# A change to a kernel

A Trainium2 kernel in raw Bass. Each change is traced through the code before it is run; then its result is given, and at the end why.

## The inputs

From the reference program:

~~~python
D_MODEL = 1024
BATCH = 1
SEQ = 512
DEPTH = 1
HEAD_DIM = 64
ATTN_SCALE = HEAD_DIM ** -0.5
SWA_Q_HEADS = 8
SWA_KV_HEADS = 2
SWA_GROUP = SWA_Q_HEADS // SWA_KV_HEADS
SWA_WINDOW = 128
SWA_BLOCK = 128
MOBA_HEADS = 8
MOBA_BLOCK = 256
MOBA_TOPK = 3
MOBA_Q_CHUNK = 32
NUM_BUCKETS = 32
MAX_EXACT = NUM_BUCKETS // 2
MAX_DISTANCE = 2048
N_ATTN_HEADS = SWA_Q_HEADS + MOBA_HEADS
SWA_Q_W = SWA_Q_HEADS * HEAD_DIM
SWA_KV_W = SWA_KV_HEADS * HEAD_DIM
MOBA_W = MOBA_HEADS * HEAD_DIM
N_BRANCHES = 2
IN_WIDTHS = (SWA_Q_W, SWA_KV_W, SWA_KV_W, MOBA_W, MOBA_W, MOBA_W, D_MODEL, D_MODEL)
IN_TOTAL = SWA_Q_W + 2 * SWA_KV_W + 3 * MOBA_W + N_BRANCHES * D_MODEL
D_FF = 4 * D_MODEL
N_MOD = 6
RMS_EPS = 1e-6
DEPTH_2 = 2
N_EVEN = (DEPTH_2 + 1) // 2
N_ODD = DEPTH_2 // 2
MIX_W = D_MODEL
A_WIDTH = MIX_W // 2
A_GROUPS = 8
A_GDIM = A_WIDTH // A_GROUPS
CHUNK = 128
B_WIDTH = MIX_W // 2
B_HEADS = 8
B_HDIM = B_WIDTH // B_HEADS
QBLOCK = 128
C_HEADS = 4
C_V = MIX_W // C_HEADS
def setup_inputs(seed=0):
    out = dict(first_inputs(seed))
    for name, value in second_inputs(seed + 1).items():
        if name != "x":
            out[name + "_2"] = value
    return out
def setup_inputs(seed=0):
    import zlib
    import numpy as np
    out = dict(_drawn_inputs(seed))
    spreads = {}
    factors = {'norm1_g': 7.591,
     'norm2_g': 2.879,
     'attn_sinks': 64.0,
     'sg_ln_g_2': 4.029,
     'sg_ln_b_2': 8.0,
     'sb_q_norm_g_2': 6.675,
     'sb_k_norm_g_2': 6.704,
     'od_conv_b_2': 8.0,
     'od_i_b_2': 64.0,
     'od_out_norm_g_2': 3.662}
    for name, (base, spread) in spreads.items():
        noise = np.random.default_rng([zlib.crc32(name.encode()), seed]).standard_normal(out[name].shape)
        drawn = base * np.exp(spread * noise) if base else spread * noise
        out[name] = jnp.asarray(drawn.astype(out[name].dtype))
    for name, factor in factors.items():
        out[name] = (out[name] * factor).astype(out[name].dtype)
    return out
~~~

## The kernel

This version passes the check below. Parts that the changes do not touch are left out, as marked.

~~~python
import itertools
from contextlib import ExitStack
import numpy as np
import concourse.bass as bass
from concourse import mybir
P = 128
S = 512
KT = 8
F32 = mybir.dt.float32
F32R = mybir.dt.float32r
ALU = mybir.AluOpType
ACT = mybir.ActivationFunctionType
# ... lines 13 to 17 left out
ARENA_N = 16800
COLS = {}
_at = 0
for _name, _n in (("ada_b", 48), ("norm1", 8), ("norm2", 8), ("final", 8), ("mix0", 8), ("mix1", 8),
# ... lines 22 to 31 left out
FIRST = [("qa", n) for n in range(4)] + [("ka", 0), ("va", 0)]
# ... lines 33 to 49 left out
def chunk_plan():
    def columns(*ks):
        return [("ada", k + d) for k in ks for d in (8, 0)]
    plan = columns(0) + FIRST[:2] + columns(1) + FIRST[2:] + columns(2, 3, 4, 5, 6) + [("vb", 0)] + columns(7)
    plan += [("vb", c) for c in (1, 2, 3)]
    late = iter([("ada", j) for j in range(16, 48)])
# ... lines 56 to 62 left out
    def mlp(tag):
        out = []
        for b in range(4):
# ... lines 66 to 74 left out
            elif (tag, b - 1) in FAST:
# ... lines 76 to 91 left out
PLAN = chunk_plan()
PARK = [("ada", k + d) for k in range(1, 7) for d in (8, 0)]
PLACES = (6656, 7680, 8704, 9728, 10752, 11776, 0, 1024, 2560, 3584, 4608, 5632)
def quarter(key):
    return key[1] % 10 if key[0] in ("m0b", "m1b", "m2b") else None
def block_of(key):
    return key[0][:2], key[1] // (10 if key[0][2:] == "b" else 8)
def ring_plan():
    turn, free, fast = {}, {}, False
    at, used, last, tail = 0, [0] * NRAW, [None] * NRAW, 0
    for key in PLAN:
        q = quarter(key)
        if key in PARK or (q is not None and q < 6):
            if q == 5:
                free[key], last[NRAW - 1] = last[NRAW - 1], key
            continue
        if key[0][2:] == "i" and block_of(key) in FAST:
            fast = True
        elif key[0][:2] not in TAGS:
# ... lines 111 to 113 left out
        at = slot + 1
        free[key], last[slot] = last[slot], key
        used[slot] += 1
        turn[key] = (slot, used[slot])
    return turn, free
def split_plan():
    out = []
    for key in PLAN:
        if key[0] == "ada" or quarter(key) is not None:
            continue
        out.append(key)
        tag, blk = key[0][:2], key[1] // 8
        if key[0][2:] == "i" and (tag, blk) in FAST and key[1] % 8 == FF[7]:
# ... lines 127 to 129 left out
SPLITS = split_plan()
NO = {key: n for n, key in enumerate(SPLITS)}
ADAS = [key for key in PLAN if key[0] == "ada"]
# ... lines 133 to 135 left out
ADA_NO = {key: n for n, key in enumerate(ADAS)}
# ... lines 137 to 163 left out
EARLY_KEYS = [("m0i", FF[j]) for j in range(EARLY)]
# ... lines 165 to 214 left out
def build(nc, W, X, CV, PAR, CON, OH, BAND, LNG, LNB, SGB, SGW, RB, OUT):
    scr = nc.dram_tensor("bias_scratch", (16, 640), F32)
    with ExitStack() as ctx:
        def sb(name, shape, dt=F32):
            return ctx.enter_context(nc.sbuf_tensor(name, shape, dt))
        sem = Sems(lambda name: ctx.enter_context(nc.semaphore(name)))
        A, B = [[sb(f"R{b}{p}", [P, KT, S], F32R) for p in "hl"] for b in range(2)]
# ... lines 222 to 225 left out
        XT = sb("XT", [P, KT, S])
# ... lines 227 to 234 left out
        ARENA = sb("ARENA", [P, ARENA_N])
        HX = nc.alloc_sbuf_tensor_at("HX", [P, 6144], F32R, offset=nc.sbuf_base - 4 * ARENA_N)
        Z = [ARENA[:, 6144 + 1024 * n:7168 + 1024 * n] for n in range(4)]
        BP = [ARENA[:, 12288 + 1024 * n:13312 + 1024 * n] for n in range(4)]
        TX = [CSB[:], RAW[:, NRAW - 1, :]]
        PSB = [ctx.enter_context(nc.psum_tensor(f"ps{i}", [P, S], F32)) for i in range(8)]
        def ps(b, lo=0, hi=S):
            return PSB[b][:, lo:hi]
        def pc(name, j=0):
            return par[:, COLS[name][0] + j:COLS[name][0] + j + 1]
# ... lines 245 to 259 left out
        class Arena:
            def __init__(self):
                self.at = 0
            def take(self, *shape):
                n = 1
                for d in shape:
                    n *= d
                v = ARENA[:, self.at:self.at + n]
                self.at += n
                assert self.at <= ARENA_N, self.at
                if len(shape) == 2:
                    v = v.rearrange("p (a b) -> p a b", b=shape[1])
                return v
        ones1, ident = cc("ones")[:, 0:1], cc("ident")
        xs = ARENA[:, 2560:6656].rearrange("p (a b) -> p a b", b=S)
        nrs = NS[:, 7, 0:4]
        ar = Arena()
        QA, KA, QB, KB = ar.take(4, S), ar.take(1, S), ar.take(4, S), ar.take(4, S)
        VA, VB = ar.take(4, 128), ar.take(4, S)
        TR, ER, PT = ar.take(2, S), ar.take(3, 1280), ar.take(2, 1280)
        sm, nsk = ar.take(4, 32), ar.take(8)
        ERS = [ER[:, z, :] for z in range(3)] + [TMP[:].rearrange("p a b -> p (a b)")[:, 0:1280]]
        GB = Arena().take(8, S)
# ... lines 283 to 288 stand in the diff
        VG = ar.take(4, S)
        LG, LB = CSB[:, 0:512], CSB[:, 512:1024]
        SQ2 = CSB[:, 0:512]
        SW, SBT, st = ar.take(8, 128), ar.take(4, 128), ar.take(4, 16)
        ar.at = at0
        stay1, PTE = ar.take(1280), ar.take(2, 1280)
        ar.at = at0 + 3840
        TAKE, stay0, band, HNEG = ar.take(2, 1280), ar.take(1280), ar.take(512), ar.take(32)
        STAY = [stay0, stay1]
        QKE = [(QE if m % 2 == 0 else KE)[:, m // 2, :] for m in range(8)]
        ar = Arena()
        QK, VO, OG, NMB = ar.take(8, S), ar.take(16, 257), ar.take(2, S), ar.take(4, S)
        HTR = [ar.take(4, 256), CSB[:].rearrange("p (a b) -> p a b", b=256)]
        LI, FX = CSB[:, 0:512], CSB[:, 512:1024]
        T2, acol, emc, cs8 = ar.take(S), ar.take(16), ar.take(16), ar.take(2, 32)
        at0 = ar.at
        CT = ar.take(2, 516)
        ar.at = at0
        WR = ar.take(2, 1280)
        SHIFT = CSB[:, 512:512 + 128 * EARLY]
# ... lines 309 to 316 left out
        def mod_col(j):
            return mod[:, j:j + 1]
        def raw(key):
            if key in PARK:
                m = PARK.index(key)
                return ARENA[:, PLACES[m]:PLACES[m] + 1024], f"park{m // 2}", 32
            q = quarter(key)
            if q is not None and q < 6:
                return (BP[q] if q < 4 else TX[q - 4]), f"park{q}", 32 + 16 * (FB[block_of(key)] + 1)
            if key in TURN:
                slot, turn = TURN[key]
                return RAW[:, slot, :], f"raw{slot}", 16 * turn
            tag, blk, p, c = key[0][:2], key[1] // 14, key[1] % 14 // 2, key[1] % 2
            made = 8 * FB[tag, blk]
            name = PRODUCTS[p][1]
            if name in ("B11", "B22", "B21"):
                return raw((tag + "b", 10 * blk + {"B11": 0, "B22": 8, "B21": 6}[name] + c))
            if name == "T2":
                return TX[c], "tadd", made + 3 + c
            if name == "T3":
                return BP[c], "tadd", made + 5 + c
            if name == "T1":
                return BP[2 + c], "tadd", made + 1 + c
            return TX[c], "tadd", made + 7 + c
# ... lines 341 to 358 left out
        def sync(e):
            for i in range(len(PLAN)):
                key = PLAN[i]
                if i == 2:
                    for k in range(0, KT, 2):
                        e.dma_start(XT[:, k:k + 2, :].rearrange("p k s -> p (k s)"),
                                    X[:, S * k:S * k + 2 * S]).then_inc(sem[f"d_x{k}"], 16)
                (tag, blk), q = block_of(key), quarter(key)
                if q is not None and q < 5 and (tag, blk - 1) in FAST:
                    e.wait_ge(sem["w_lo"], split_of(tag, blk - 1, (3, 4, 5)[q // 2], q % 2) + 1)
                elif q == 0 and tag == "m1":
                    e.wait_ge(sem["u_lo"], 4)
                    e.wait_ge(sem["o_lo"], 12)
                elif q == 0 and tag == "m0":
                    e.wait_ge(sem["br_lo"], 8)
                elif q == 4 and tag == "m0":
                    e.wait_ge(sem["shift"], 4)
                elif q == 0:
                    e.wait_ge(sem["ol"], 8)
                before = BEFORE.get(key)
                if before is not None:
                    if before[0] == "ada":
                        e.wait_ge(sem["ada"], ADA_NO[before] + 1)
                    elif quarter(before) == 5:
                        e.wait_ge(sem["w_lo"], split_of(*block_of(before), 5, 1) + 1)
                    elif quarter(before) in (6, 7):
                        e.wait_ge(sem["tadd"], 8 * FB[block_of(before)] + 1 + quarter(before))
                    elif quarter(before) is not None:
# ... lines 387 to 391 left out
                if key == PARK[8]:
                    e.wait_ge(sem["ss"], 1)
                dst, there, _ = raw(key)
                e.dma_start(dst, W[i]).then_inc(sem[there], 16)
# ... lines 396 to 404 left out
        free = {}
        def tensor(e):
            def open_bank(b):
                for name, v in free.pop(b, ()):
                    e.wait_ge(sem[name], v)
# ... lines 410 to 413 left out
            def gemm(jobs, x, ready=None, mid=None, mid_at=5, ks=range(KT)):
                for at, k in enumerate(ks):
                    if at == mid_at and mid is not None:
                        mid()
                    for key, b, after in jobs:
                        n = NO[key]
# ... lines 420 to 426 left out
                        t = three(b, WH[:, s, w], WL[:, s, w], x[0][:, k, :], x[1][:, k, :], at == 0, at == KT - 1)
                        if at == KT - 1:
                            t.then_inc(sem["mm"])
                for key, b, after in jobs:
                    free[b] = (after,)
            def vgemm_part(tag, c0, c, x, banks, after):
# ... lines 433 to 435 left out
                for tt, b in enumerate(banks):
                    if c == 0:
                        open_bank(b)
                    for kk in range(2):
                        k = 2 * c + kk
                        last = k == KT - 1
# ... lines 442 to 448 left out
                        elif last:
# ... lines 450 to 452 left out
            def token_sums(sq, c0, first=True, last=True):
                for tt in range(4):
                    t = e.matmul(PSB[6][:, c0 + tt:c0 + tt + 1], sq[:, 128 * tt:128 * tt + 128], ones1,
# ... lines 456 to 459 left out
                    t = e.transpose(ps(b, 128 * tt, 128 * tt + 128), spread_col(cols[:, tt:tt + 1], P), ident)
                t.then_inc(sem[done])
            def sums(i):
                e.wait_ge(sem["ssq"], SSQ[i + 1])
                open_bank(6)
                token_sums(SQ, 0).then_inc(sem["ss"])
                free[6] = (("rs", RS[i] + 1),)
            def sums_wide(i):
                e.wait_ge(sem["ssq"], SSQ[i + 1])
                open_bank(7)
                e.matmul(ps(7), cc("ones"), SQ[:], start=True, stop=True).then_inc(sem["ss"])
                free[7] = (("sqrt", NORM[i] + 1),)
            def bring(i):
                e.wait_ge(sem["rs"], RS[i] + 2)
                open_bank(7)
                spread(NS[:, i, 0:4], 7, "spr")
                free[7] = (("rb", BRING[i]),)
            def condition():
                e.wait_ge(sem["cs"], 1)
                e.wait_ge(sem["d_c"], 16)
# ... lines 480 to 485 stand in the diff
            def norm_start():
                e.wait_ge(sem["d_con"], 16)
                for at, times in ((2, 2), (3, 2), (4, 2), (5, 2), (6, 1)):
                    e.wait_ge(sem["ssq"], at)
# ... lines 490 to 503 stand in the diff
                    for n in ns:
# ... lines 505 to 510 stand in the diff
                            t.then_inc(sem["mm"])
                            free[n] = (("qkv", n + 1),)
                for ns in ((0, 1), (2,), (3,), (4,), (5,)):
                    part(ns, 0)
                    part(ns, 1)
                for k in range(2, 7):
                    part(range(6), k)
                part((0, 1, 2), 7)
                part((3, 4, 5), 7)
                vgemm_part("vb", 0, 0, A, VBANKS, ("tok", 0))
                e.wait_ge(sem["d_oh"], 48)
                for n, (lo, hi) in enumerate(((0, 512), (512, 640))):
                    open_bank(2 + n)
                    e.matmul(PSB[2 + n][0:16, 0:hi - lo], rbt[0:32, :], oh[0:32, lo:hi],
                             start=True, stop=True).then_inc(sem["vb_ps"])
                    free[2 + n] = (("vb_sb", n + 1),)
                vgemm_part("vb", 0, 1, A, VBANKS, ("tok", 0))
                e.wait_ge(sem["qkv"], 6)
# ... lines 529 to 535 stand in the diff
                kind, c = heads(j)[0], j % 4
                b, c0, w, _ = score_at(j, e_, i)
                q, k = (QA[:, c, :], KA[:, 0, :]) if kind == "s" else (QB[:, c, :], KB[:, c, :])
                k0 = max(0, 128 * (i - 1)) if kind == "s" else 0
                r = slice(64 * e_, 64 * e_ + 64)
                e.matmul(ps(b, c0, c0 + w), q[r, 128 * i:128 * i + 128], k[r, k0:k0 + w],
                         start=True, stop=True).then_inc(sem["qk"])
            def scores(j):
                if j == 0:
                    e.wait_ge(sem["qkv"], 5)
                if j >= 4:
                    e.wait_ge(sem["side"], j + 1)
                if j < 4:
                    for i in range(4):
                        if i % 2 == 0:
                            open_bank(2 + i // 2)
                            open_bank(4 + i // 2)
                        score(j, 0, i)
                        score(j, 1, i)
                else:
                    for b in (2, 4):
# ... lines 557 to 576 left out
                        for jj in range(1 if i == 0 else 2):
                            c0 = SPT[i] - (0 if half == 0 else SPT[2]) + 128 * jj
                            t = e.transpose(ps(b, c0, c0 + 128), E[:, 256 * i + 128 * jj:256 * i + 128 * jj + 128],
                                            ident)
                    t.then_inc(sem["tr"])
                    free[b] = (("ptA", turned(j) + m + 1),)
            def turn_moba(j):
                groups = [(2, ((0, 0),)), (3, ((0, 1), (0, 3))), (4, ((1, 0),)), (5, ((1, 1), (1, 3))),
                          (7, ((0, 2), (1, 2)))]
                for m, (b, parts) in enumerate(groups):
                    open_bank(b)
                    c0 = 0
                    for e_, jb in parts:
                        for i in range(jb, 4):
                            at = MOFF[i] + 128 * jb
                            t = e.transpose(ps(b, c0, c0 + 128), ERS[2 * (j % 2) + e_][:, at:at + 128], ident)
                            c0 += 128
                    t.then_inc(sem["tr"])
                    free[b] = (("ptA", turned(j) + m + 1),)
            def values(j):
# ... lines 597 to 603 stand in the diff
                if kind == "s":
                    for i in range(4):
                        js = [0] if i == 0 else [i - 1, i]
                        for m, jb in enumerate(js):
                            for e_ in range(2):
                                at = SPT[i] + 128 * m
                                t = e.matmul(PSB[6][64 * e_:64 * e_ + 64, 128 * i:128 * i + 128],
                                             VA[:, jb, 64 * e_:64 * e_ + 64], PT[:, e_, at:at + 128],
                                             start=(m == 0), stop=(m == len(js) - 1))
                else:
                    for jb in range(4):
                        for e_, h in enumerate(hs):
                            t = e.matmul(PSB[6][64 * e_:64 * e_ + 64, 128 * jb:512], VB[:, jb, 64 * h:64 * h + 64],
                                         PT[:, e_, MPT[jb]:MPT[jb] + WID[jb]], start=(jb == 0), stop=(jb == 3))
                t.then_inc(sem["pv"])
                free[6] = (("o_lo", j + 1),)
            def gb(n):
                gemm([(("gb", n), n % 2 if n < 2 else WIDE[n % 4], ("gb", n + 1))], A)
            def attention():
                e.wait_ge(sem["d_con2"], 32)
# ... lines 624 to 644 left out
            def merge():
# ... lines 646 to 659 left out
                for n in range(0, 8):
                    if n == 0:
                        gemm([(("wo", j), WIDE[j], ("res_x", RES["wo"] + j + 1)) for j in range(2)], A, lambda k: ("br_lo", k + 1))
                    elif n > 1:
                        gemm([(("wo", n), WIDE[n % 4], ("res_x", RES["wo"] + n + 1))], A)
            def shift_rows():
                e.wait_ge(sem["w_lo"], NO[EARLY_KEYS[-1]] + 1)
                open_bank(0)
                for j in range(EARLY):
                    src = raw(EARLY_KEYS[j])[0]
                    for k in range(KT):
                        g = k % 4
                        t = e.matmul(PSB[0][32 * g:32 * g + 32, 128 * j:128 * j + 128], spread_col(mod_col(24 + k), 32),
                                     src[:, 128 * k:128 * k + 128], start=(k < 4), stop=(k > 3))
                t.then_inc(sem["shift"])
                free[0] = (("shift", 2),)
            def shift_columns():
                e.wait_ge(sem["shift"], 2)
                open_bank(1)
                for j in range(EARLY):
                    t = e.matmul(PSB[1][:, j:j + 1], SHIFT[:, 128 * j:128 * j + 128], ones1, start=True, stop=True)
# ... lines 681 to 689 left out
            def product(tag, blk, p):
# ... lines 691 to 697 left out
                for c in range(2):
# ... lines 699 to 702 left out
                    for tt, b in enumerate(banks):
# ... lines 704 to 717 left out
                        elif c == 1:
                            t.then_inc(sem["pt"])
                for tt, b in enumerate(banks):
                    if not kept:
                        free[b] = (read_done((tag, blk), p, tt),)
                    elif ends:
# ... lines 724 to 746 left out
            def fast_block(tag, blk, x, ready, norm):
                def job(c):
                    return (tag + "i", 8 * blk + FF[c]), in_bank(tag, blk, c), ("mlp_rr", count(tag, 8 * blk + c))
                for c in range(8):
                    if (tag, blk) == ("m0", 0) and c < EARLY:
# ... lines 752 to 754 left out
                        elif c == 1:
                            shift_columns()
                    elif (tag, blk, c) == ("m0", 0, EARLY):
                        gemm([job(c)], x, lambda k: ("h2_lo", k + 1))
                    elif blk == 0 and c == 0:
                        gemm([job(0), job(1)], x, ready, lambda: token_norm(tag, norm), 3)
                    elif blk or c > 1:
# ... lines 762 to 784 left out
            def head_norm(c):
                b = 2 if c else 7
                open_bank(b)
                for m in (2 * c, 2 * c + 1):
                    e.wait_ge(sem["hsq"], m + 1)
                    for tt in range(4):
                        t = e.matmul(PSB[b][:, 8 * m + 2 * tt:8 * m + 2 * tt + 2],
# ... lines 792 to 803 left out
            def spatial():
                e.wait_ge(sem["sw"], 1)
                for gp in range(4):
                    b = WIDE[(2 + gp) % 4]
                    open_bank(b)
                    for tt in range(4):
                        e.wait_ge(sem["ln2"], 4 * tt + 4)
                        for g in (2 * gp, 2 * gp + 1):
                            r0 = 64 * (g % 2)
                            t = e.matmul(PSB[b][r0:r0 + 64, 128 * tt:128 * tt + 128], VG[:, tt, 64 * g:64 * g + 64],
# ... lines 814 to 853 left out
            def st_values(m):
# ... lines 855 to 859 left out
                for jb in range(4):
                    for e_ in range(2):
                        h = 2 * m + e_
                        t = e.matmul(PSB[6][64 * e_:64 * e_ + 64, 128 * jb:512], VE[:, jb, 64 * h:64 * h + 64],
# ... lines 864 to 950 left out
            def gate_columns():
                e.wait_ge(sem["wgs"], 1)
                open_bank(2)
                for k in range(KT):
                    g, c0 = k % 4, COLS["wg"][0] + 32 * k
                    t = e.matmul(PSB[2][32 * g:32 * g + 32, :], par[:, c0:c0 + 32], XT[:, k, :],
# ... lines 957 to 965 left out
            def odd_out():
                def part(j, ks):
                    n, b = NO["owo", j], owo_bank(j)
                    s = n % NHL
                    for k in ks:
# ... lines 971 to 975 left out
                        t = three(b, WH[:, s, w], WL[:, s, w], G[0][:, k, :], G[1][:, k, :], k == 0, k == KT - 1)
                        if k == KT - 1:
# ... lines 978 to 986 left out
            def odd():
# ... lines 988 to 990 left out
                for o in range(2, 8):
# ... lines 992 to 994 left out
                    elif o == 3:
# ... lines 996 to 1002 left out
                for i in range(4):
                    for c0, src in ((0, LI), (16, FX)):
                        t = e.transpose(PSB[6][:, c0 + 4 * i:c0 + 4 * i + 4], src[0:4, 128 * i:128 * i + 128],
# ... lines 1006 to 1035 left out
        def scalar(e):
            his = iter(range(len(SPLITS)))
            def hi(times=1):
                for n in itertools.islice(his, times):
                    src, there, value = raw(SPLITS[n])
# ... lines 1041 to 1043 left out
                    e.activation(slot(n)[0], src, ACT.Copy).then_inc(sem["w_hi"])
# ... lines 1045 to 1055 left out
                e.wait_ge(sem["hsqrt"], 2 * c + 2)
                e.activation(HNEG[:, 8 * c:8 * c + 8], q, ACT.Copy, scale=-1.0).then_inc(sem["hneg"])
            def sqrt_wide(i):
                e.wait_ge(sem["ss"], NORM[i] + 1)
                e.activation(SQ[:], ps(7), ACT.Sqrt, scale=1.0 / 1024, bias=pc("eps")).then_inc(sem["sqrt"])
            def bring(i):
                e.wait_ge(sem["spr"], SPREAD[i])
                e.activation(SQ[:], ps(7), ACT.Copy).then_inc(sem["rb"])
            def square(i, k, x_done):
                e.wait_ge(sem[x_done[0]], x_done[1])
                if k == 0:
                    e.activation(SQ[:], XT[:, 0, :], ACT.Square).then_inc(sem["sq"])
                    return
                if k > 4:
                    e.wait_ge(sem["ssq"], SSQ[i] + k - 4)
                e.activation(TMP[:, k % 4, :], XT[:, k, :], ACT.Square).then_inc(sem["sq"])
            def fold(k, g, x_done, dst=F):
                e.wait_ge(sem[x_done[0]], x_done[1])
                e.activation(dst[0][:, k, :], XT[:, k, :], ACT.Identity, scale=g).then_inc(sem["fhi"])
            def gain(k):
# ... lines 1076 to 1081 stand in the diff
                e.dma_start(con[:, 0:NCON0], CON[:, 0:NCON0]).then_inc(sem["d_con"], 16)
                e.wait_ge(sem["cs"], 2)
# ... lines 1084 to 1098 stand in the diff
                    e.activation(A[0][:, k, :], TMP[:, k % 4, :], ACT.Identity,
                                 bias=mod_col(k)).then_inc(sem["h1_hi"])
                    if k == 1:
                        hi(3)
                    elif k == 5:
                        hi()
            def keep(key, dst, b, done):
                e.wait_ge(sem["mm"], NO[key] + 1)
                e.activation(dst, ps(b), ACT.Copy).then_inc(sem[done])
            def first_projections():
                keep(("qa", 0), QA[:, 0, :], 0, "qkv")
                keep(("qa", 1), QA[:, 1, :], 1, "qkv")
                hi()
                keep(("qa", 2), QA[:, 2, :], 2, "qkv")
                hi()
                keep(("qa", 3), QA[:, 3, :], 3, "qkv")
                keep(("ka", 0), KA[:, 0, :], 4, "qkv")
# ... lines 1116 to 1122 stand in the diff
                    if tt < 3:
                        e.wait_ge(sem["vmm"], tt + 1)
                    else:
                        e.wait_ge(sem["mm"], NO["vb", 3] + 1)
                    e.activation(VB[:, tt, :], ps(VBANKS[tt]), ACT.Copy).then_inc(sem["tok"])
            def softmax(j):
                for m, (e_, i) in enumerate(tiles(j)):
                    z, (_, _, w, off) = 2 * (j % 2) + e_, score_at(j, e_, i)
                    E = ERS[z][:, off:off + w]
                    e.wait_ge(sem["smx"], 8 * j + m + 1)
                    e.activation(E, E, ACT.Exp, bias=sm[:, z, i:i + 1], scale=-1.0,
                                 accum_out=sm[:, z, 8 + i:9 + i]).then_inc(sem["exp"])
            def sinks(j):
                z = 2 * (j % 2)
                e.wait_ge(sem["dn"], 4 * j + 2)
                e.activation(sm[:, z:z + 2, 16:20], sm[:, z:z + 2, 16:20], ACT.Exp).then_inc(sem["skx"])
            def pt_copy(j, m, dst, src):
                e.wait_ge(sem["tr"], turned(j) + m + 1)
                if m == 0:
                    if j:
# ... lines 1143 to 1145 left out
                e.activation(dst, src, ACT.Copy).then_inc(sem["ptA"])
# ... lines 1147 to 1204 left out
            def norm2():
# ... lines 1206 to 1208 left out
                for k in range(KT):
                    e.wait_ge(sem["nrm1"], k + 1)
                    e.activation(F[0][:, k, :], TMP[:, k % 4, :], ACT.Identity,
                                 bias=mod_col(24 + k)).then_inc(sem["h2_hi"])
                    if k in (1, 5):
                        hi()
            def fast_block(tag, blk, norm):
                at, lows = FB[tag, blk], count_lo(tag, 8 * blk) - 1
                for c in range(8):
# ... lines 1218 to 1222 left out
                    if (tag, blk) == ("m0", 0) and c < EARLY:
                        e.wait_ge(sem["scaled"], c + 1)
                        e.wait_ge(sem["shift"], 4)
                        e.activation(x, x, ACT.Relu, bias=NS[:, 1, c:c + 1]).then_inc(sem["mlp_rr"])
# ... lines 1227 to 1271 left out
            def late_fold(tag, at):
                k = LATE[at]
                e.wait_ge(sem["yx"], ADDED[tag] + (9 + at if tag == "m0" else 5 + at // 2))
                e.activation(F[0][:, k, :], XT[:, k, :], ACT.Identity,
                             scale=gs[:, k:k + 1] if tag == "m0" else pc("mix1", k)).then_inc(sem["fhi"])
            def final_square(at):
# ... lines 1278 to 1280 left out
                elif at < 5:
# ... lines 1282 to 1284 left out
                e.activation(TMP[:, at % 4, :] if at else SQ2, XT[:, k, :], ACT.Square,
                             scale=pc("final", k)).then_inc(sem["sqf"])
# ... lines 1287 to 1336 left out
            def st_copies(m):
                def copy(g, dst, src):
# ... lines 1339 to 1341 left out
                    e.activation(dst, src, ACT.Copy).then_inc(sem["sptA"])
# ... lines 1343 to 1353 left out
            def even():
# ... lines 1355 to 1375 left out
                for tt in range(4):
# ... lines 1377 to 1380 left out
                    e.activation(VE[:, tt, :], ps(EBANKS[tt]), ACT.Identity,
# ... lines 1382 to 1409 left out
                for k in range(8):
                    fold(k, pc("mlp0", k), ("res_x", RES["ewo"] + k + 1))
                    square(3, k, ("res_x", RES["ewo"] + k + 1))
                    hi()
            def conv(o):
                n = OQK[o]
                e.wait_ge(sem["c_rr"], o + 1)
                e.activation(TMP[:, o % 4, :], CT[:, o % 2, 3:515], ACT.Identity, scale=pc("convw", 4 * n + 3),
                             bias=pc("convb", n)).then_inc(sem["cv0"])
            def silu(o):
                e.wait_ge(sem["cv"], 3 * o + 3)
                e.activation(QK[:, OQK[o], :], TMP[:, o % 4, :], ACT.Silu).then_inc(sem["silu"])
# ... lines 1422 to 1424 left out
            def v_odd(half):
                for tt in range(4):
# ... lines 1427 to 1431 left out
                    e.activation(VO[:, at:at + 2, 1:257], blocks(ps((0, 1, 4, 5)[tt]), 2), ACT.Identity,
                                 scale=NS[:, 4, tt:tt + 1]).then_inc(sem["tok"])
            def ml_a(h):
# ... lines 1435 to 1438 left out
                for i in range(4):
                    ac = acol[:, 4 * i + h:4 * i + h + 1]
                    e.activation(WR[:, q, OFF[i]:OFF[i] + 128], TMP[:, j, 128 * i:128 * i + 128], ACT.Exp,
                                 bias=ac).then_inc(sem["wx"])
                    if i < 3:
                        e.activation(WR[:, q, OFF[i] + 128:OFF[i] + WID[i]], NMB[:, h, 128 * (i + 1):512], ACT.Exp,
                                     bias=ac).then_inc(sem["wx"])
# ... lines 1446 to 1468 left out
            def odd():
# ... lines 1470 to 1488 left out
                e.activation(T2, T2, ACT.Ln, bias=1.0).then_inc(sem["gx"])
# ... lines 1490 to 1494 left out
                e.activation(emc, PSB[6][:, 16:32], ACT.Exp).then_inc(sem["em"])
# ... lines 1496 to 1510 left out
                        ml_a(h + 1)
                    e.wait_ge(sem["og_rr"], 2 * h + 1)
                    e.activation(OG[:, 0, :], OG[:, 0, :], ACT.Sigmoid).then_inc(sem["og"])
                    og(2 * h + 1)
                    if h == 3:
                        hi()
                    ml_hi(h)
                hi()
                for k in range(8):
                    fold(k, pc("mlp1", k), ("res_x", RES["owo"] + k + 1))
                    square(5, k, ("res_x", RES["owo"] + k + 1))
                    if k:
                        hi()
            start()
            first_projections()
            attention()
            merge()
            norm2()
            mlp("m0", None)
            even()
            mlp("m1", 3)
# ... lines 1532 to 1538 stand in the diff
                    e.wait_ge(sem["w_hi"], n + 1)
                    e.tensor_tensor(wl, src, r32(wh), ALU.subtract).then_inc(sem["w_lo"])
            def ada():
                key = next(adas)
                j, (src, there, value) = key[1], raw(key)
                c0 = COLS["ada_b"][0] + j
                e.wait_ge(sem[there], value)
                e.tensor_tensor_reduce(src, src, CSB[:], 1.0, par[:, c0:c0 + 1], ALU.mult, ALU.add,
                                       mod_col(j)).then_inc(sem["ada"])
            def scale_shift(k):
                if k < 4:
                    ada()
                ada()
            def mean_eps(i, n):
                e.wait_ge(sem["ss"], NORM[i] + 1)
                e.tensor_scalar(n, PSB[6][:, 0:4], 1.0 / 1024, EPS, ALU.mult, ALU.add).then_inc(sem["rs"])
            def rsqrt(i, n):
                e.wait_ge(sem["sqrt"], NORM[i] + 1)
                e.reciprocal(n, n).then_inc(sem["rs"])
            def sums(i):
                mean_eps(i, NS[:, i, 0:4])
# ... lines 1560 to 1565 left out
            def rest(dst, k, src, hi_done, done):
                e.wait_ge(sem[hi_done[0]], hi_done[1])
                e.tensor_tensor(dst[1][:, k, :], src, r32(dst[0][:, k, :]), ALU.subtract).then_inc(sem[done])
# ... lines 1569 to 1573 left out
                e.tensor_tensor(XT[:, k, :], ps(b), XT[:, k, :], ALU.add).then_inc(sem[done])
            def add_gated(k, b, gate, done):
                e.scalar_tensor_tensor(XT[:, k, :], ps(b), gate, XT[:, k, :], ALU.mult, ALU.add).then_inc(sem[done])
            def start():
                def scaled(k):
                    e.wait_ge(sem["g1"], k + 1)
                    e.scalar_tensor_tensor(TMP[:, k % 4, :], XT[:, k, :], gs[:, 8 + k:9 + k], ps(7), ALU.mult,
                                           ALU.mult).then_inc(sem["nrm0"])
                def shifted_rest(k):
                    e.wait_ge(sem["h1_hi"], k + 1)
                    e.scalar_tensor_tensor(A[1][:, k, :], TMP[:, k % 4, :], mod_col(k), r32(A[0][:, k, :]), ALU.add,
                                           ALU.subtract).then_inc(sem["h1_lo"])
                e.wait_ge(sem["cs"], 4)
                e.wait_ge(sem["d_par"], 16)
                scale_shift(0)
                for k in range(1, KT):
                    e.wait_ge(sem["sq"], k + 1)
                    if k > 1:
                        e.wait_ge(sem["ssq"], k - 1)
                    e.tensor_tensor(xs[:, 0, :], xs[:, 0, :], xs[:, k, :], ALU.add).then_inc(sem["ssq"])
# ... lines 1594 to 1606 stand in the diff
                    if k == 2:
                        lo()
                    elif k < 7:
                        ada()
                    shifted_rest(k)
                lo()
                sk = COLS["sinks"][0]
                e.tensor_scalar(nsk, par[:, sk:sk + 8], -1.0, None, ALU.mult).then_inc(sem["nsk"])
            def first_projections():
                lo(2)
                e.wait_ge(sem["d_oh"], 48)
                for n, (c0, c1) in enumerate(((0, 512), (512, 640))):
                    e.wait_ge(sem["vb_ps"], n + 1)
                    e.tensor_tensor(vbias[0:16, c0:c1], PSB[2 + n][0:16, 0:c1 - c0], ohm[0:16, c0:c1],
                                    ALU.add).then_inc(sem["vb_sb"])
                lo(3)
            def softmax(j):
                kind, hs = heads(j)
                for e_ in range(2):
                    e.wait_ge(sem[f"d_T{e_}"], 16 * (j + 1))
# ... lines 1627 to 1641 left out
            def swa_sinks(j):
                for e_, h in enumerate(heads(j)[1]):
                    z = 2 * (j % 2) + e_
                    e.wait_ge(sem["smx"], 8 * j + 8)
                    e.tensor_scalar(sm[:, z, 16:20], sm[:, z, 0:4], pc("sinks", h), None, ALU.add).then_inc(sem["dn"])
# ... lines 1647 to 1669 left out
            def attention():
                for n in range(NP + 1):
# ... lines 1672 to 1675 left out
                    ada()
# ... lines 1677 to 1679 left out
                    ada()
                    lo()
                    if n < NP:
                        ada()
                    if n:
                        close(n - 1, B, n - 1)
                for n in range(6):
                    ada()
                    lo()
                lo()
            def merge():
# ... lines 1691 to 1704 left out
                e.wait_ge(sem["ada"], 48)
# ... lines 1706 to 1708 left out
                for k in range(8):
                    e.wait_ge(sem["mm"], NO["wo", k] + 1)
                    e.wait_ge(sem[f"d_r{k % 4}"], 32)
                    add_gated(k, WIDE[k % 4], mod_col(16 + k), "res_x")
# ... lines 1713 to 1720 left out
            def norm2():
# ... lines 1722 to 1729 left out
                def shifted_rest(k):
                    e.wait_ge(sem["h2_hi"], k + 1)
                    e.scalar_tensor_tensor(F[1][:, k, :], TMP[:, k % 4, :], mod_col(24 + k), r32(F[0][:, k, :]),
                                           ALU.add, ALU.subtract).then_inc(sem["h2_lo"])
                scaled(0)
                for k in range(1, KT):
# ... lines 1736 to 1741 left out
                e.tensor_scalar(NS[:, 1, 0:EARLY], PSB[1][:, 0:EARLY], 1.0 / 32, None, ALU.mult).then_inc(sem["shift"])
                cf, cm = COLS["final"][0], COLS["mix0"][0]
                e.tensor_tensor(gs[:, 0:8], par[:, cf:cf + 8], par[:, cm:cm + 8], ALU.mult)
            def t_add(tag, blk, name, c):
# ... lines 1746 to 1751 left out
                elif name == "T2":
# ... lines 1753 to 1755 left out
                elif name == "T3":
# ... lines 1757 to 1759 left out
                else:
                    e.wait_ge(sem["tadd"], 8 * at + 5 + c)
                    e.wait_ge(sem["w_lo"], split_of(tag, blk, 2, c) + 1)
                    b21 = raw((tag + "b", 10 * blk + 6 + c))[0]
# ... lines 1764 to 1794 left out
            def fast_block(tag, blk, norm):
# ... lines 1796 to 1799 left out
                def h_lo(name, k, m, src):
                    e.wait_ge(sem["mlp_hi"], lows + 4 * k + m)
                    e.tensor_tensor(combo(name, False, k), src, r32(combo(name, True, k)),
                                    ALU.subtract).then_inc(sem["mlp_lo"])
                for c in range(8):
                    i, k, did = 8 * blk + c, c // 2, 16 * at + 4 * (c // 2)
                    if (tag, blk) == ("m0", 0) and c < EARLY:
                        e.wait_ge(sem["h2_lo"], KT)
# ... lines 1808 to 1812 left out
                    if c % 2 == 0:
# ... lines 1814 to 1819 left out
                        elif c == 4:
                            t_add(tag, blk, "T1", 1)
                            t_add(tag, blk, "T2", 0)
                        elif c == 6:
# ... lines 1824 to 1840 left out
                for s in range(1, 14):
# ... lines 1842 to 1854 left out
                    elif s in (5, 7):
                        t_add(tag, blk, "T4", s // 2 - 2)
                    elif s == 4 and (tag, blk + 1) not in FAST:
                        kept_read(tag, blk)
                    elif s % 2 == 0 and s != 4 and (adds or s > 8):
# ... lines 1860 to 1881 left out
                elif adds:
                    y_read(tag, blk, 5)
            def quarter_sum(tag, n):
                row, col = TURNS[n]
                for half, b in enumerate(TURN_BANKS[n]):
                    f = 4 * col + 2 * half
                    e.wait_ge(sem["ytr"], 8 * FTAGS.index(tag) + 2 * n + half + 1)
                    if tag == "m0":
                        for d in range(2):
                            x = XT[:, f + d, 256 * row:256 * row + 256]
                            e.scalar_tensor_tensor(x, ps(b, 256 * d, 256 * d + 256), mod_col(40 + f + d), x, ALU.mult,
# ... lines 1893 to 1896 left out
            def late_rest(tag, at):
                k = LATE[at]
                e.wait_ge(sem["fhi"], FOLD[tag] + at + 1)
                e.scalar_tensor_tensor(F[1][:, k, :], XT[:, k, :], gs[:, k:k + 1] if tag == "m0" else pc("mix1", k),
                                       r32(F[0][:, k, :]), ALU.mult, ALU.subtract).then_inc(sem["flo"])
            def token_mean(tag, norm):
                n = NS[:, 3, 0:4]
                e.wait_ge(sem["tss"], STAGS.index(tag) + 1)
                e.tensor_scalar(n, PSB[6][:, 0:4], 1.0 / 1024, EPS, ALU.mult, ALU.add).then_inc(sem["tms"])
# ... lines 1906 to 1910 left out
            def sums_both():
                na, nb, done = NS[:, 5, 0:4], NS[:, 6, 0:4], sem["rs"]
                e.wait_ge(sem["ss"], 4)
                e.tensor_scalar(na, PSB[6][:, 0:4], 1.0 / 1024, EPS, ALU.mult, ALU.add).then_inc(done)
                e.tensor_scalar(nb, PSB[6][:, 4:8], 1.0 / 1024, None, ALU.mult).then_inc(done)
# ... lines 1916 to 1930 left out
            def head_norm(c):
                for m in (2 * c, 2 * c + 1):
                    mul, add = (1.0, 64 * EPS) if m % 2 == 0 else (1.0 / 64, EPS)
                    e.wait_ge(sem["hss"], 2 * c + 2)
                    e.tensor_scalar(HN[:, 8 * m:8 * m + 8], PSB[2 if c else 7][:, 8 * m:8 * m + 8], mul, add, ALU.mult,
# ... lines 1936 to 1939 left out
            def head_apply(c):
                e.wait_ge(sem["hspr"], c + 1)
                e.wait_ge(sem["gqk"], 1)
                e.scalar_tensor_tensor(QKE[2 * c + 1], QKE[2 * c + 1], pc("qn"), ps(6 if c else 7), ALU.mult,
                                       ALU.mult).then_inc(sem["kn"])
            def scale_x(k):
                e.scalar_tensor_tensor(XT[:, k, :], XT[:, k, :], pc("final", k), ps(6), ALU.mult,
# ... lines 1947 to 1983 left out
            def even():
# ... lines 1985 to 1992 left out
                e.tensor_tensor(pc("qn"), pc("qn"), pc("kn"), ALU.mult).then_inc(sem["gqk"])
# ... lines 1994 to 2020 left out
                for k in range(3, KT):
# ... lines 2022 to 2027 left out
                for m in range(4):
# ... lines 2029 to 2037 left out
                    elif m == 3:
# ... lines 2039 to 2070 left out
                for k in range(8):
                    e.wait_ge(sem["mm"], NO["ewo", k] + 1)
                    add_x(k, ewo_bank(k), "res_x")
                    fold(k, pc("mlp0", k), "ewo")
# ... lines 2075 to 2083 left out
            def taps(o):
                n, t = OQK[o], TMP[:, o % 4, :]
                e.wait_ge(sem["cv0"], o + 1)
                for d in range(3):
                    if d:
                        e.wait_ge(sem["cv"], 3 * o + d)
                    e.scalar_tensor_tensor(t, CT[:, o % 2, d:d + S], pc("convw", 4 * n + d), t, ALU.mult,
# ... lines 2091 to 2166 left out
            def ml_gate(h, e_):
# ... lines 2168 to 2171 left out
                e.scalar_tensor_tensor(TMP[:, e_, :], ps(2 + e_), pc("ong", 2 * h + e_), OG[:, e_, :], ALU.mult,
# ... lines 2173 to 2179 left out
            def odd():
# ... lines 2181 to 2202 left out
                e.tensor_copy(acol, PSB[6][:, 0:16]).then_inc(sem["ac"])
# ... lines 2204 to 2226 left out
                for k in range(8):
# ... lines 2228 to 2231 left out
                    fold(k, pc("mlp1", k), "owo")
# ... lines 2233 to 2245 left out
        def gpsimd(e):
            e.memset(orow, 1.0).then_inc(sem["cs"])
# ... lines 2248 to 2312 left out
def kernel(**inputs):
    import concourse.bacc as bacc
    from concourse.bass_utils import run_bass_kernel_spmd
    v = {k: np.asarray(a) for k, a in inputs.items()}
    def std(w):
        return w.reshape(8, 128, 128).transpose(1, 0, 2).reshape(128, 1024)
    def wide(w, c):
        return w.reshape(8, 128, 512)[2 * c:2 * c + 2].transpose(1, 0, 2).reshape(128, 1024)
    win, ada = v["w_in"][0], v["ada_w"][0]
    wqa = win[:, 0:512].reshape(1024, 2, 4, 64).transpose(0, 2, 1, 3).reshape(1024, 512)
    wba = v["w_branch_a"][0].reshape(2, 4, 64, 1024).transpose(1, 0, 2, 3).reshape(512, 1024)
    wbr = np.concatenate([wba, v["w_branch_b"][0]], axis=0)
    ev, od = v["ev_w_in_2"][0], v["od_w_in_2"][0]
    wg = np.zeros((1024, 32), od.dtype)
    wg[:, 0:8] = od[:, 3072:3080]
    cols = {"qa": wqa, "ka": win[:, 512:640], "va": win[:, 640:768], "qb": win[:, 768:1280],
            "kb": win[:, 1280:1792], "ga": win[:, 2304:3328], "gb": win[:, 3328:4352], "br": wbr,
            "wo": v["w_out"][0], "m0i": v["w_mlp_in"][0], "m1i": v["mlp_w1_2"][0], "m2i": v["mlp_w1_2"][1],
            "eq": ev[:, 1024:1536], "ek": ev[:, 1536:2048], "eu": ev[:, 0:512], "ewo": v["ev_w_out_2"][0],
            "oqk": od[:, 0:1024], "oo": od[:, 2048:3072], "owo": v["od_w_out_2"][0]}
    wides = {"vb": win[:, 1792:2304], "evg": ev[:, 512:1024], "ev": ev[:, 2048:2560]}
    downs = {"m0o": v["w_mlp_out"][0], "m1o": v["mlp_w2_2"][0], "m2o": v["mlp_w2_2"][1]}
    quarters = {t + "b": downs[t + "o"] for t in TAGS}
# ... lines 2336 to 2342 stand in the diff
        elif k in downs:
            blk, m = n // 8, n % 8
            W[i] = std(downs[k][1024 * blk:1024 * blk + 1024, 128 * m:128 * m + 128])
        elif k in quarters:
            blk, half, col, c = n // 10, int(n % 10 > 3), int(n % 10 in (2, 3, 4, 5, 8, 9)), n % 2
            r0 = 1024 * blk + 512 * half + 256 * c
            W[i] = quarters[k][r0:r0 + 256, 512 * col:512 * col + 512].reshape(2, 128, 512).transpose(
                1, 0, 2).reshape(128, 1024)
        elif k == "ov":
            W[i] = wide(od[:, 1024 + 512 * (n // 4):1536 + 512 * (n // 4)], n % 4)
        else:
            W[i] = wide(wides[k], n)
    par = np.zeros((P, NPAR), np.float32)
    def setp(name, a):
        par[:, COLS[name][0]:COLS[name][1]] = a
    def col8(a):
        return a.reshape(-1, 128).T
    setp("ada_b", col8(v["ada_b"]))
    for name, a in (("norm1", v["norm1_g"]), ("norm2", v["norm2_g"]), ("final", v["final_g"]),
                    ("mix0", v["mix_norm_g_2"][0]), ("mix1", v["mix_norm_g_2"][1]),
# ... lines 2363 to 2375 left out
    arrays = {
        "W": W,
# ... lines 2378 to 2393 left out
~~~

## The check

Each version is built for the chip and then run in the instruction-level simulator with its race detector on. The run must end, and the outputs must be finite and agree with the reference within bounds. A version can fail by a data race, a semaphore race, a deadlock, NaN or inf, wrong values, a read of memory that it has not written, or a refusal by the build. The simulator fills memory that was never written with NaN and refuses most reads of bytes that still belong to an earlier tile.

## Change 1, to the kernel above

~~~diff
--- before.py
+++ after.py
@@ -283,6 +283,7 @@
         oh, ohm, vbias = (ARENA[:, 13312 + 640 * n:13952 + 640 * n] for n in range(3))
         rbt = ARENA[:, 15232:15248]
         crow, orow = ARENA[0:1, 15248:16272], ARENA[0:1, 16272:16400]
+        CCOL = ARENA[:, 16400:16408]
         ar = Arena()
         QE, KE, VE, MX, HN = ar.take(4, S), ar.take(4, S), ar.take(4, S), ar.take(4, S), ar.take(64)
         at0 = ar.at
@@ -480,6 +481,15 @@
                 for half in range(2):
                     e.matmul(ps(half), orow, crow[:, 512 * half:512 * half + 512], start=True,
                              stop=True).then_inc(sem["cs"])
+                for k in range(KT):
+                    t = e.matmul(PSB[2][:, k:k + 1], crow[:, 128 * k:128 * k + 128], orow[:, 0:1], start=True, stop=True)
+                t.then_inc(sem["va_tr"])
+            def columns_of_second_tile(j, at):
+                src = raw(("ada", j))[0]
+                for k in range(KT):
+                    t = e.matmul(PSB[3][:, at:at + 1], src[:, 128 * k:128 * k + 128], CCOL[:, k:k + 1],
+                                 start=k == 0, stop=k == KT - 1)
+                t.then_inc(sem["va_tr"])
             def keep_busy(times):
                 for _ in range(times):
                     e.matmul(PSB[5][:, 0:128], ident, ident, start=True, stop=True)
@@ -490,14 +500,15 @@
                     keep_busy(times)
                 e.wait_ge(sem["ssq"], 7)
                 token_sums(xs[:, 0, :], 0).then_inc(sem["ss"])
+                e.wait_ge(sem["va"], 1)
+                e.wait_ge(sem["park0"], 32)
+                columns_of_second_tile(9, 0)
                 e.wait_ge(sem["rs"], RS[0] + 2)
                 spread(nrs, 7, "spr")
                 free[7] = (("nrm0", 8),)
-                keep_busy(6)
-                e.wait_ge(sem["nrm0"], 1)
-                keep_busy(2)
+                columns_of_second_tile(1, 1)
+                free[3] = (("ada", 4),)
                 e.wait_ge(sem["h1_hi"], 1)
-                keep_busy(1)
             def first_projections():
                 def part(ns, k):
                     e.wait_ge(sem["h1_lo"], k + 1)
@@ -505,6 +516,7 @@
                         wh, wl = slot(n)
                         if k == 0:
                             e.wait_ge(sem["w_lo"], n + 1)
+                            open_bank(n)
                         w = slice(128 * k, 128 * k + 128)
                         t = three(n, wh[:, w], wl[:, w], A[0][:, k, :], A[1][:, k, :], k == 0, k == KT - 1)
                         if k == KT - 1:
@@ -529,7 +541,7 @@
                 for tt in range(4):
                     t = e.transpose(ps(4, 128 * tt, 128 * tt + 128), TMP[:, 0, 128 * tt:128 * tt + 128], ident)
                 t.then_inc(sem["va_tr"])
-                free[4] = (("va", 1),)
+                free[4] = (("va", 2),)
                 for c in (2, 3):
                     vgemm_part("vb", 0, c, A, VBANKS, ("tok", 0))
             def score(j, e_, i):
@@ -597,7 +609,7 @@
                 kind, hs = heads(j)
                 e.wait_ge(sem["ptA"], turned(j + 1))
                 if j == 0:
-                    e.wait_ge(sem["va"], 1)
+                    e.wait_ge(sem["va"], 2)
                 if j == 4:
                     e.wait_ge(sem["tok"], 4)
                 open_bank(6)
@@ -1076,6 +1088,9 @@
                 g = pc("norm1", k)
                 e.wait_ge(sem["ada"], 2 * k + 1)
                 e.activation(gs[:, 8 + k:9 + k], mod_col(8 + k), ACT.Identity, scale=g, bias=g).then_inc(sem["g1"])
+            def second_tile(j, at):
+                e.wait_ge(sem["va_tr"], 2 + at)
+                e.activation(mod_col(j), PSB[3][:, at:at + 1], ACT.Identity, bias=pc("ada_b", j)).then_inc(sem["ada"])
             def start():
                 e.dma_start(crow, bass.AP(CV.tensor, CV.offset, [[0, 1], [1, 1024]])).then_inc(sem["d_c"], 16)
                 e.dma_start(par[:, 0:NPAR0], PAR[:, 0:NPAR0]).then_inc(sem["d_par"], 16)
@@ -1084,15 +1099,20 @@
                 e.activation(CSB[:, 0:512], ps(0), ACT.Silu)
                 e.wait_ge(sem["cs"], 3)
                 e.activation(CSB[:, 512:1024], ps(1), ACT.Silu).then_inc(sem["cs"])
+                e.wait_ge(sem["va_tr"], 1)
+                e.activation(CCOL, PSB[2][:, 0:8], ACT.Silu).then_inc(sem["va"])
                 gain(0)
                 for k in range(KT):
                     e.wait_ge(sem[f"d_x{k - k % 2}"], 16)
                     e.activation(xs[:, k, :], XT[:, k, :], ACT.Square).then_inc(sem["sq"])
                 hi(2)
                 sqrt(nrs, RS[0] + 1)
+                second_tile(9, 0)
+                gain(1)
                 hi(1)
-                gain(1)
                 for k in range(KT):
+                    if k == 1:
+                        second_tile(1, 1)
                     if k > 1:
                         gain(k)
                     e.wait_ge(sem["nrm0"], k + 1)
@@ -1116,7 +1136,7 @@
                 hi()
                 keep(("va", 0), TMP[:, 0, :], 5, "qkv")
                 hi()
-                e.wait_ge(sem["va_tr"], 1)
+                e.wait_ge(sem["va_tr"], 4)
                 e.activation(VA.rearrange("p a b -> p (a b)"), ps(4), ACT.Copy).then_inc(sem["va"])
                 hi()
                 for tt in range(4):
@@ -1532,7 +1552,7 @@
             odd()
             mlp("m2", 5)
         def vector(e):
-            los, adas = iter(range(len(SPLITS))), iter(ADAS)
+            los, adas = iter(range(len(SPLITS))), iter([key for key in ADAS if key[1] not in (1, 9)])
             def lo(times=1):
                 for n in itertools.islice(los, times):
                     src, (wh, wl) = raw(SPLITS[n])[0], slot(n)
@@ -1594,13 +1614,13 @@
                 lo(2)
                 mean_eps(0, nrs)
                 rsqrt(0, nrs)
-                scale_shift(1)
                 e.wait_ge(sem["spr"], 1)
                 scaled(0)
                 scaled(1)
+                lo()
                 shifted_rest(0)
                 shifted_rest(1)
-                lo(3)
+                lo(2)
                 for k in range(2, KT):
                     scale_shift(k)
                     scaled(k)
@@ -2336,7 +2356,9 @@
     plan = chunk_plan()
     W = np.empty((len(plan), 128, 1024), np.float32)
     for i, (k, n) in enumerate(plan):
-        if k == "ada":
+        if k == "ada" and n in (1, 9):
+            W[i] = std(ada[:, 128 * n:128 * n + 128])
+        elif k == "ada":
             W[i] = ada[:, 128 * n:128 * n + 128].T
         elif k in cols:
             W[i] = std(cols[k][:, 128 * n:128 * n + 128])
~~~

### Trace

**Step 1. The hunks in order.**
- Layout: `CCOL = ARENA[:, 16400:16408]`, new.
- Tensor `condition()`: eight matmuls into PSB[2] columns 0..7, then va_tr +1. New `columns_of_second_tile(j, at)` writes PSB[3] column `at`, va_tr +1.
- Tensor `norm_start`: waits va 1 and park0 32, runs tile (9,0), spread, tile (1,1), sets `free[3] = ("ada", 4)`; some `keep_busy` calls and the nrm0 1 wait go.
- Tensor `part`: `open_bank(n)` at k == 0.
- `free[4]` now va 2; `values` waits va 2.
- Scalar: new `second_tile(j, at)` writes mod_col(j), ada +1.
- Scalar `start`: CCOL Silu with va +1, `second_tile(9, 0)`, `gain(1)` moved, `second_tile(1, 1)` at k == 1.
- Scalar: va_tr wait raised 1 to 4.
- Vector: `adas` skips 1 and 9; `scale_shift(1)` removed; `lo` calls moved.
- Host: W for ada 1 and 9 uses `std`.

**Step 2. Space and operands.** `orow` ends at 16400 and CCOL ends at 16408, below ARENA_N 16800. The highest park place ends at 12776, `xs` ends at 6656, and `oh`, `ohm`, `vbias` and `rbt` end at 15248. CCOL overlaps none of these. The column matmuls take lhsT `crow[:, 128k:128k+128]` as [1,128] and rhs `orow[:, 0:1]` as [1,1], giving [128,1]. That is legal.

**Step 3. Values.** `std` puts W row 128k+p at partition p, columns 128k..128k+127. Then `src[:, 128k:...]` as lhsT against `CCOL[:, k]` sums over p and k, leaving output feature m on partition m. CCOL[p,k] = silu(c[128k+p]). Bias ada_b column j is added. This equals the old dot product. Column 1's `start` clears bank 3's bits, but column 0's group is already finished and its data stay.

**Step 4. Counts of va_tr and va.** va_tr: condition 1, tile 9 gives 2, tile 1 gives 3, transposes 4. The waits are 1, 2+0, 2+1 and 4, all from one engine in order. va: CCOL 1, VA 2; the waits are 1 and 2. These match.

**Step 5. Does ada having two incrementing engines make a semaphore race?** Vector's `scale_shift(0)` does 8 and 0, bringing ada to 1 and 2, ahead of its ssq increments. Tensor waits ssq 7 before tile 9, so scalar's increment is the third. `gain(1)` waits ada 3. Vector's next `ada()` is in `scale_shift(2)`, after `shifted_rest(1)` waits h1_hi 2, which scalar gives after `second_tile(1, 1)`, the fourth. So 9 and 1 keep places 3 and 4, and `ADA_NO[before] + 1` in sync still holds.

**Step 6. Deadlock?** Scalar needs va_tr 2; tensor gives it after ssq 7, va 1 and park0 32. Vector computes rs after sqrt, and scalar issues sqrt before `second_tile(9, 0)`. Vector's `scaled(1)` needs g1 2, which follows `second_tile(9, 0)`. `lo()` for split 2 needs w_hi 3, given by `hi(2)` and `hi(1)` before the loop. `lo(2)` needs w_hi 4 and 5, given by `hi(3)` at k == 1 after h1_hi 2. `open_bank(3)` needs ada 4, which scalar gives at k == 1 after nrm0 1. No cycle appears.

**Step 7. Bank 2.** The CCOL read precedes `part((2,),0)`: tensor waits va 1 in `norm_start`. Ordered.

**Step 8. Bank 3 between the two tiles.** Scalar reads `PSB[3][:, 0:1]` in `second_tile(9, 0)`. Tensor writes `PSB[3][:, 1:2]` in `columns_of_second_tile(1, 1)`. What puts the read first? Tensor waits only `rs` at RS[0] + 2 before `spread`. That rs comes from vector's reciprocal, which waits on scalar's sqrt, and scalar issues `second_tile(9, 0)` after that sqrt. Nothing tensor waits on follows the read: no wait for ada 3 or g1. The bytes are disjoint, but the bank and quadrants are the same. The Trainium skill's PSUM page states that a TensorE write and a ScalarE read of one bank and quadrant at the same time collide even at disjoint columns. Usually the read follows the sqrt quickly while tensor has a reciprocal and four transposes to get through, so overlap in time is possible rather than certain; the order itself is absent.

**Step 9. mod_col(1) on scalar.** At k == 1 the queue holds:
`e.activation(mod_col(j), PSB[3][:, at:at + 1], ...).then_inc(sem["ada"])`,
`e.wait_ge(sem["nrm0"], k + 1)`,
`e.activation(A[0][:, k, :], TMP[:, k % 4, :], ACT.Identity, bias=mod_col(k))`.
Does nrm0 2 imply that the first one finished? nrm0 2 is vector's `scaled(1)`, waiting g1 2, and g1 2 is `gain(1)`, issued before `second_tile(1, 1)`. So it says nothing about ada 4. Before the change, mod_col(1) was written by vector ahead of `scaled(1)`, and nrm0 2 covered it; removing `scale_shift(1)` removed that cover. `gain` is skipped at k == 1, so no ada wait stands between. The VectorE page of the Trainium skill reports that a ScalarE result used as the next op's per-partition `scale` is read stale without a semaphore, so queue order does not close this one-column bias read. The same kernel waits on its own increments elsewhere, as `gain(1)` does on ada 3 for mod_col(9).

**Step 10. Other readers of mod_col(1).** Vector's `shifted_rest(1)` waits h1_hi 2, which scalar posts after both activations in order. That read has its wait; only scalar's own bias read is open.

**Step 11. Weighing.** The read-after-write of mod_col(1) on scalar is unordered on every schedule; the bank 3 pair is also unordered and comes slightly earlier, though its overlap depends on timing. Both are the same kind of fault. Counts, layout, values and progress hold. The forecast is a report from the race detector during `start`, at mod_col(1) or at bank 3.

Verdict before the run: it fails with a data race (chance of passing: 10 in 100).

### Result

The version failed with a data race.

~~~text
PsumBankConflict: PSUM bank conflict (core 0): PE WRITE(ps3) and the earlier Activation READ(ps3) both use PSUM bank 3, partitions 0-31, and nothing orders them: the earlier instruction is Activation instruction #19 and engine PE is only synchronized with Activation instructions through #18.
Prior Instruction I-836 : ACT Activation wait:S[va_tr]>=2 out=[dt.float32@mod_set+9:[[48, 128], [1, 1]]] in=[dt.float32@ps3_set:[[512, 128], [1, 1]], dt.float32@par_set+9:[[421, 128], [1, 1]], 1, 0] func=ActivationFunctionType.Identity  update:S[ada]++1
Current Instruction I-7907 :  PE Matmult out=[dt.float32@ps3_set+1:[[512, 128], [1, 1]]] in=[dt.float32@ARENA_set+16400:[[16800, 128], [1, 1]], dt.float32@ARENA_set+7680:[[16800, 128], [1, 128]]] start_tensor_calc=True stop_tensor_calc=False tile_size=(128, 128) tile_position=(0, 0) 
~~~

## Trying a fix

Step 8 found it: PE's write of ps3+1 for tile (1,1) has no order after Activation #19, the ps3 read posting ada 3. PE must wait ada 3, keeping the shared bank. Step 9's unordered mod_col(1) bias read is the same slip; scalar must wait ada 4.

~~~diff
--- before.py
+++ after.py
@@ -507,4 +507,5 @@
                 spread(nrs, 7, "spr")
                 free[7] = (("nrm0", 8),)
+                e.wait_ge(sem["ada"], 3)
                 columns_of_second_tile(1, 1)
                 free[3] = (("ada", 4),)
@@ -1114,4 +1115,5 @@
                     if k == 1:
                         second_tile(1, 1)
+                        e.wait_ge(sem["ada"], 4)
                     if k > 1:
                         gain(k)
~~~

Ada 3 is posted by the bank 3 read itself, and ada 4 by the write of mod_col(1), so both pairs gain their order. Vector posts ada 5 only after h1_hi 2, so neither wait can be filled early. Scalar posts ada 3 without needing tile (1,1), and that tile gives va_tr 3 for ada 4, so no cycle arises. Left-out lines carry the remaining risk of a hidden second fault. Chance of passing: 85 in 100.

The patched version passed the check.

The run confirms that the pair of waits passes the check (not run on a chip). The patch cures the bank 3 fault and keeps the change whole. It gives up any overlap of the first tile's read with the second tile's matmuls. No run tested either wait alone, so the need for the ada 4 wait rests on the code.

## Why change 1 failed

The deciding rule comes from the message and from the Trainium skill's PSUM page: engines are kept apart by bank and quadrant, so disjoint columns do not help. Before the change the printed start-up code did not use this bank until the projections, so no such pair arose there.

A chip could be harmed: by that page, a TensorE write that overlaps a ScalarE read raises `PSUM_COLLISION` and mostly returns wrong data. Whether the two overlap depends on timing (not run).

The trace in hindsight. Step 8 decided it, with the right pair, bank and missing wait.

Step 2 is false: "The highest park place ends at 12776"; 11776 + 1024 = 12800, still clear of CCOL at 16400. Step 9 misquotes: "a ScalarE result used as the next op's per-partition `scale`"; the page measured a ScalarE accumulator output there, so applying it to this bias is an inference.

The second fault of step 9, the unordered `mod_col(1)`, stands in the failing version's code, but the message stops before it. The patched version closes it with `e.wait_ge(sem["ada"], 4)`; no run showed it alone.

The first result settles the bank 3 doubt only.

To carry over. When small matmul results share a PSUM bank by column, check that each read by another engine is ordered, one way or the other, against every TensorE write to the same bank and quadrant. A wait on an instruction issued just before the read does not cover the read.
